# A change to a kernel

A Trainium2 kernel in Tile for eight cores. Each change is traced through the code before it is run; then its result is given, and at the end why.

## The inputs

From the reference program:

~~~python
D_MODEL = 2048
BATCH = 1
SEQ = 1024
DEPTH = 1
CHUNK = 64
N_META = 16
D_MIX = D_MODEL
POOL_WIDTH = D_MIX // 2
POOL_WINDOWS = (2, 4, 8, 16)
POOL_GROUP = POOL_WIDTH // len(POOL_WINDOWS)
ATTN_WIDTH = D_MIX - POOL_WIDTH
HEAD_DIM = 64
N_Q_HEADS = ATTN_WIDTH // HEAD_DIM
N_KV_HEADS = max(1, N_Q_HEADS // 8)
GQA_GROUP = N_Q_HEADS // N_KV_HEADS
KV_WIDTH = N_KV_HEADS * HEAD_DIM
WINDOW = 128
WINDOW_CHUNKS = WINDOW // CHUNK
EPS = 1e-6
NEG_INF = -1e30
IN_COLS = 2 * POOL_WIDTH + ATTN_WIDTH + 2 * KV_WIDTH + ATTN_WIDTH
SPLITS = [POOL_WIDTH,
          2 * POOL_WIDTH,
          2 * POOL_WIDTH + ATTN_WIDTH,
          2 * POOL_WIDTH + ATTN_WIDTH + KV_WIDTH,
          2 * POOL_WIDTH + ATTN_WIDTH + 2 * KV_WIDTH]
kernel_name = "hymba_pool_swa_sink_hybrid"
_drawn_inputs = setup_float32
def setup_float32(seed: int = 0) -> dict:
    key = jax.random.key(0)
    ks = jax.random.split(key, 10)
    f32 = jnp.float32
    x = jax.random.normal(ks[0], (BATCH, SEQ, D_MODEL), f32)
    meta_tokens = jax.random.normal(ks[1], (N_META, D_MODEL), f32)
    norm_g = 1.0 + 0.02 * jax.random.normal(ks[2], (DEPTH, D_MODEL), f32)
    w_in = jax.random.normal(ks[3], (DEPTH, D_MODEL, IN_COLS), f32) * D_MODEL ** -0.5
    pool_w = jax.random.normal(ks[4], (DEPTH, len(POOL_WINDOWS), POOL_GROUP, POOL_GROUP), f32) * POOL_GROUP ** -0.5
    pool_scale = 1.0 + 0.02 * jax.random.normal(ks[5], (DEPTH, POOL_WIDTH), f32)
    q_norm_g = 1.0 + 0.02 * jax.random.normal(ks[6], (DEPTH, HEAD_DIM), f32)
    k_norm_g = 1.0 + 0.02 * jax.random.normal(ks[7], (DEPTH, HEAD_DIM), f32)
    sinks = 0.5 * jax.random.normal(ks[8], (DEPTH, N_Q_HEADS), f32)
    w_out = jax.random.normal(ks[9], (DEPTH, D_MIX, D_MODEL), f32) * D_MIX ** -0.5
    return {"x": x, "meta_tokens": meta_tokens, "norm_g": norm_g, "w_in": w_in,
            "pool_w": pool_w, "pool_scale": pool_scale, "q_norm_g": q_norm_g,
            "k_norm_g": k_norm_g, "sinks": sinks, "w_out": w_out}
def setup_float32(seed=0):
    import zlib
    import numpy as np
    out = dict(_drawn_inputs(seed))
    spreads = {}
    factors = {'meta_tokens': 2.816,
     'norm_g': 5.44,
     'pool_scale': 7.857,
     'q_norm_g': 8.0,
     'k_norm_g': 8.0,
     'sinks': 8.0}
    for name, (base, spread) in spreads.items():
        noise = np.random.default_rng([zlib.crc32(name.encode()), seed]).standard_normal(out[name].shape)
        drawn = base * np.exp(spread * noise) if base else spread * noise
        out[name] = __import__('jax').numpy.asarray(drawn.astype(out[name].dtype))
    for name, factor in factors.items():
        out[name] = (out[name] * factor).astype(out[name].dtype)
    return out
def setup_inputs():
    return {k: jnp.asarray(v).astype(jnp.bfloat16) for k, v in setup_float32(0).items()}
~~~

## The kernel

This version passes the check below.

~~~python
import ml_dtypes
import numpy as np
import concourse.bass as bass
import concourse.tile as tile
from concourse import mybir
from concourse.replica_groups import (
    PhysicalAddress,
    get_dma_mask_from_physical,
    logical_to_physical_core_id,
)
BF = mybir.dt.bfloat16
F32 = mybir.dt.float32
ACT = mybir.ActivationFunctionType
ALU = mybir.AluOpType
AX = mybir.AxisListType
EPS = 1e-6
NEG = -1e30
WINDOWS = (2, 4, 8, 16)
P = 128
KW = 208
CBW = 354
KVINC = 16
SENT = 16 + 5 * 16 + 6 * 8
FILL = 2
def input_shard_spec():
    return {}
def peer(arm, rank):
    base = arm.logical - arm.logical % 8
    phys = logical_to_physical_core_id(base + rank, arm.node_id_4, trn_type="TRN2")
    return phys, PhysicalAddress.from_phys(phys, node_id=arm.node_id_4)
def engines(src, dst, taken, n):
    free = get_dma_mask_from_physical(src, dst) & ~taken
    mine = [e for e in range(16) if free >> e & 1][:n]
    assert len(mine) == n
    return sum(1 << e for e in mine)
def constants():
    cb = np.zeros((8, P, CBW), np.float32)
    i = np.arange(P)
    for pid in range(8):
        h, j = pid // 4, pid % 4
        w = WINDOWS[j]
        s = i[:, None]
        t = i[None, :]
        cb[pid, :, 0:128] = np.where((t >= s) & (t - s < w), 1.0 / w, 0.0) - (t == s)
        t = t[:, 0:16]
        cb[pid, :, 128:144] = np.where(t - (s - 128) < w, 1.0 / w, 0.0)
        if h == 0:
            halo = np.where((s >= 64) & (s < 80) & (t - (s - 80) < w), 1.0 / w, 0.0)
        else:
            halo = np.where((s < 64) & (t - (s - 64) < w), 1.0 / w, 0.0)
        cb[pid, :, 144:160] = halo
        cb[pid, 0:64, 160] = 1.0
        cb[pid, 64:128, 161] = 1.0
        cb[pid, 0, 162:290] = 1.0
        if h == 0:
            cb[pid, 0, 290:354] = NEG
    return cb.astype(ml_dtypes.bfloat16)
def kernel(tc, ins, outs):
    nc = tc.nc
    pid = nc.sync.partition_id()
    h = nc.sync.snap(pid // 4)
    j = nc.sync.snap(pid % 4)
    ckv = nc.sync.snap((pid % 2) * 128 + ((pid % 4) // 2) * 64 + 3072)
    x = ins["x"][0]
    meta = ins["meta_tokens"]
    w_in = ins["w_in"][0]
    w_out = ins["w_out"][0]
    out = outs[0][0]
    cb_d = nc.inline_tensor(constants(), name="cband")
    id_d = nc.inline_tensor(np.eye(P, dtype=np.float32).astype(ml_dtypes.bfloat16), name="cident")
    with (
        tc.sbuf_pool(name="sb", bufs=1) as sb,
        tc.sbuf_pool(name="wk", bufs=2) as wk,
        tc.psum_pool(name="pt", bufs=2) as pst,
        tc.psum_pool(name="pa", bufs=4) as psa,
        tc.psum_pool(name="ps", bufs=1) as pss,
    ):
        ident = sb.tile([P, P], BF, name="ident")
        ng_n = sb.tile([16, P], BF, name="ng_n")
        gqk = sb.tile([P, 2, 64], BF, name="gqk")
        sinkb = sb.tile([P, 4], BF, name="sinkb")
        psc = sb.tile([P, 256], BF, name="psc")
        pw = sb.tile([P, 2, 256], BF, name="pw")
        cb = sb.tile([P, CBW], BF, name="cb")
        xn = [[sb.tile([P, 1024], BF, name=f"xn{b}{c}") for c in range(2)] for b in range(4)]
        xh = sb.tile([80, 2048], BF, name="xh")
        xr = sb.tile([P, 4, 512], BF, name="xr")
        wkv = sb.tile([P, 16, 64], BF, name="wkv")
        wpv = [sb.tile([P, 4, 256], BF, name=f"wpv{i}") for i in range(4)]
        wq = [sb.tile([P, 8, 256], BF, name=f"wq{i}") for i in range(2)]
        wg = sb.tile([P, 16, 512], BF, name="wg")
        wo = sb.tile([P, 16, 512], BF, name="wo")
        zw = sb.tile([P, 512], BF, name="zw")
        def win(c0, n, k0=0, nk=16):
            return w_in[k0 * P : (k0 + nk) * P, bass.ds(c0, n)].rearrange("(k p) c -> p k c", p=P)
        nc.vector.memset(zw[:], 0.0)
        sy = nc.sync
        def load_x(b):
            for c in range(2):
                sy.dma_start(out=xn[b][c][:], in_=x[bass.ds(h * 512 + b * P, P), c * 1024 : c * 1024 + 1024])
        load_x(0)
        nc.scalar.dma_start(out=ident[:], in_=id_d[:, :])
        nc.scalar.dma_start(out=ng_n[:], in_=ins["norm_g"][0].rearrange("(k p) -> k p", p=P))
        load_x(1)
        for i in range(4):
            sy.dma_start(out=wpv[i][:], in_=win(j * 256, 256, i * 4, 4))
        load_x(2)
        sy.dma_start(out=wkv[:], in_=win(ckv, 64))
        load_x(3)
        sy.dma_start(out=xh[0:64, :], in_=x[bass.ds(h * 448, 64), :])
        sy.dma_start(out=xh[64:80, :], in_=meta[:, :])
        for i in range(2):
            sy.dma_start(out=wq[i][:], in_=win(j * 256 + 2048, 256, i * 8, 8))
        sy.dma_start(out=cb[:], in_=cb_d[bass.ds(pid, 1), :, :].rearrange("a p c -> (a p) c"))
        sy.dma_start(out=wg[:, :, 0:256], in_=win(j * 256 + 1024, 256))
        sy.dma_start(out=wg[:, :, 256:512], in_=win(j * 256 + 3328, 256))
        sy.dma_start(out=sinkb[:], in_=ins["sinks"][0, bass.ds(j * 4, 4)].partition_broadcast(P))
        sy.dma_start(out=psc[:], in_=ins["pool_scale"][0, bass.ds(j * 256, 256)].partition_broadcast(P))
        nc.scalar.dma_start(out=gqk[:, 0, :], in_=ins["q_norm_g"][0].partition_broadcast(P))
        nc.scalar.dma_start(out=gqk[:, 1, :], in_=ins["k_norm_g"][0].partition_broadcast(P))
        sy.dma_start(
            out=pw[:],
            in_=ins["pool_w"][0, bass.ds(j, 1)].rearrange("a (t p) d -> p (a t) d", p=P),
        )
        wps = psa.tile([P, 512], F32, name="acc")
        for i in range(7):
            nc.tensor.matmul(wps[:], zw[:, 0:128], zw[:], start=True, stop=True)
        gT = sb.tile([P, 16], F32, name="gT")
        gps = pst.tile([P, 1024], BF, name="tp")
        nc.tensor.transpose(gps[:, 0:16], ng_n[:], ident[0:16, 0:16])
        nc.vector.tensor_copy(gT[:], gps[:, 0:16])
        gvec = sb.tile([P, 64], F32, name="gvec")
        nsink = sb.tile([P, 4], F32, name="nsink")
        pws = sb.tile([P, 2, 256], BF, name="pws")
        mhalf = sb.tile([P, 16], F32, name="mhalf")
        nc.gpsimd.memset(mhalf[:], -0.5)
        kvm = sb.tile([P, 5, 64], BF, name="kvm")
        kvx = sb.tile([P, 2, 5, 64], BF, name="kvx")
        KN = sb.tile([P, 5, P], BF, name="KN")
        KTe = sb.tile([P, 4, KW], BF, name="KTe")
        KTo = sb.tile([P, 4, KW], BF, name="KTo")
        V1 = sb.tile([80, 4, 64], BF, name="V1")
        PV = [sb.tile([P, 256], BF, name=f"PV{b}") for b in range(4)]
        PVh = sb.tile([80, 256], BF, name="PVh")
        pvhT = sb.tile([P, 2, 80], BF, name="pvhT")
        Pm = [sb.tile([P, 4, KW], BF, name=f"Pm{i}") for i in range(2)]
        nc.gpsimd.memset(kvm[:, 4, :], 0.0)
        nc.gpsimd.memset(pvhT[:], 0.0)
        nc.gpsimd.memset(KTe[64:128, :, :], 0.0)
        nc.gpsimd.memset(KTo[0:64, :, :], 0.0)
        for i in range(2):
            nc.gpsimd.memset(Pm[i][0:64, :, 144:KW], 0.0)
            nc.gpsimd.memset(Pm[i][64:128, :, 0:64], 0.0)
        hTp = [sb.tile([P, 16, 256], BF, name=f"hT{i}") for i in range(2)]
        hT = [hTp[b // 2][:, :, b % 2 * P : b % 2 * P + P] for b in range(4)]
        hTh = sb.tile([P, 16, 80], BF, name="hTh")
        rs = sb.tile([P, 8], F32, name="rs")
        rsh = sb.tile([P, 8], F32, name="rsh")
        sqj = sb.tile([P, 2048], BF, name="sqj")
        qT = [sb.tile([P, 2, 256], BF, name=f"qT{i}") for i in range(2)]
        q2 = [sb.tile([P, 2, 256], BF, name=f"q2{i}") for i in range(2)]
        qrs = [sb.tile([P, 2, 4], F32, name=f"qrs{i}") for i in range(2)]
        al = [sb.tile([P, 4, 4, P], BF, name=f"al{b}") for b in range(4)]
        pieces = [(0, 0, 512), (1, 0, 512), (2, 0, 256), (2, 256, 256), (3, 0, 256), (3, 256, 256)]
        stl = [sb.tile([P, 2, 4, n], BF, name=f"stl{b}{c0}") for b, c0, n in pieces]
        mTs = sb.tile([P, 4, 512], BF, name="mTs")
        def prep_t(b, half):
            tp = pst.tile([P, 1024], BF, name="tp")
            for k in range(8):
                nc.tensor.transpose(tp[:, k * P : (k + 1) * P], xn[b][half][:, k * P : (k + 1) * P], ident[:])
            nc.vector.tensor_tensor(
                hT[b][:, half * 8 : half * 8 + 8, :],
                tp[:].rearrange("p (k t) -> p k t", t=P),
                gT[:, half * 8 : half * 8 + 8].unsqueeze(2).to_broadcast([P, 8, P]),
                op=ALU.mult,
            )
        ssq = {}
        def prep_sq(b):
            ss = wk.tile([P, 2], F32, name="ss")
            for half in range(2):
                nc.scalar.activation(sqj[:, 0:1024], xn[b][half][:], ACT.Square, accum_out=ss[:, half : half + 1])
            ssq[b] = ss
        def prep_rs(b):
            ss = ssq[b]
            s1 = wk.tile([P, 1], F32, name="s1")
            nc.vector.tensor_tensor(s1[:], ss[:, 0:1], ss[:, 1:2], op=ALU.add)
            ms = wk.tile([P, 1], F32, name="ms")
            nc.vector.tensor_scalar(ms[:], s1[:], 1.0 / 2048, EPS, op0=ALU.mult, op1=ALU.add)
            nc.gpsimd.tensor_tensor(rs[:, b : b + 1], ms[:], mhalf[:, 0:1], op=ALU.pow)
            nc.gpsimd.tensor_scalar(rsh[:, b : b + 1], rs[:, b : b + 1], 0.5, None, op0=ALU.mult)
        def halo_t(half):
            tp = pst.tile([P, 1024], BF, name="tp")
            for k in range(8):
                kk = half * 8 + k
                nc.tensor.transpose(tp[:, k * 80 : (k + 1) * 80], xh[:, kk * P : (kk + 1) * P], ident[0:80, 0:80])
            nc.vector.tensor_tensor(
                hTh[:, half * 8 : half * 8 + 8, :],
                tp[:, 0:640].rearrange("p (k t) -> p k t", t=80),
                gT[:, half * 8 : half * 8 + 8].unsqueeze(2).to_broadcast([P, 8, 80]),
                op=ALU.mult,
            )
        def halo_sq():
            ss = wk.tile([P, 2], F32, name="ss")
            nc.scalar.activation(sqj[0:80, :], xh[:], ACT.Square, accum_out=ss[0:80, 0:1])
            ssq[4] = ss
        def halo_rs():
            ms = wk.tile([P, 1], F32, name="ms")
            nc.vector.tensor_scalar(ms[0:80, :], ssq[4][0:80, 0:1], 1.0 / 2048, EPS, op0=ALU.mult, op1=ALU.add)
            nc.gpsimd.tensor_tensor(rs[0:80, 4:5], ms[0:80, :], mhalf[0:80, 0:1], op=ALU.pow)
        def mm_kv(b, acc):
            for k in range(16):
                nc.tensor.matmul(acc[:, 0:64], hT[b][:, k, :], wkv[:, k, :], start=(k == 0), stop=(k == 15))
        def ev_kv(b, acc):
            nc.scalar.activation(kvm[:, b, :], acc[:, 0:64], ACT.Copy, scale=rs[:, b : b + 1])
        def mm_pv(b, acc, i):
            for k in range(4 * i, 4 * i + 4):
                nc.tensor.matmul(acc[:, 0:256], hT[b][:, k, :], wpv[i][:, k % 4, :], start=(k == 0), stop=(k == 15))
        def ev_pv(b, acc):
            nc.scalar.activation(PV[b][:], acc[:, 0:256], ACT.Copy, scale=rs[:, b : b + 1])
        def halo():
            acc = psa.tile([P, 512], F32, name="acc")
            for k in range(16):
                nc.tensor.matmul(acc[0:80, 0:64], hTh[:, k, :], wkv[:, k, :], start=(k == 0), stop=(k == 15))
            nc.scalar.activation(kvm[0:80, 4, :], acc[0:80, 0:64], ACT.Copy, scale=rs[0:80, 4:5])
        def halo_pv():
            acc = psa.tile([P, 512], F32, name="acc")
            for c in range(2):
                for k in range(16):
                    nc.tensor.matmul(
                        acc[:, c * 32 : c * 32 + 32],
                        wpv[k // 4][:, k % 4, c * P : (c + 1) * P],
                        hTh[:, k, 48:80],
                        start=(k == 0),
                        stop=(k == 15),
                    )
            nc.vector.tensor_copy(pvhT[:, :, 48:80], acc[:, 0:64].rearrange("p (c t) -> p c t", t=32))
        def halo_pv2():
            tp = pst.tile([P, 1024], BF, name="tp")
            for c in range(2):
                nc.tensor.transpose(tp[0:80, c * P : (c + 1) * P], pvhT[:, c, :], ident[:])
            nc.scalar.activation(PVh[:], tp[0:80, 0:256], ACT.Copy, scale=rs[0:80, 4:5])
        def late_consts():
            nc.gpsimd.tensor_tensor(gvec[:], gqk[:, 0, :], gqk[:, 1, :], op=ALU.mult)
            nc.gpsimd.tensor_scalar(gvec[:], gvec[:], 0.125, None, op0=ALU.mult)
        def late_consts2():
            nc.gpsimd.tensor_scalar(nsink[:], sinkb[:], -1.0, None, op0=ALU.mult)
            nc.gpsimd.tensor_tensor(pws[:], pw[:], psc[:].unsqueeze(1).to_broadcast([P, 2, 256]), op=ALU.mult)
        def knorm():
            K = kvx[:, 0, :, :]
            ksq = wk.tile([P, 5, 64], F32, name="ksq")
            nc.vector.tensor_tensor(ksq[:], K, K, op=ALU.mult)
            kss = wk.tile([P, 5], F32, name="kss")
            nc.vector.tensor_reduce(kss[:], ksq[:], axis=AX.X, op=ALU.add)
            kms = wk.tile([P, 5], F32, name="kms")
            nc.vector.tensor_scalar(kms[:], kss[:], 1.0 / 64, EPS, op0=ALU.mult, op1=ALU.add)
            krs = wk.tile([P, 5], F32, name="krs")
            nc.gpsimd.tensor_tensor(krs[:], kms[:], mhalf[:, 0:5], op=ALU.pow)
            kt = wk.tile([P, 5, 64], F32, name="kt")
            nc.vector.tensor_tensor(kt[:], K, krs[:].unsqueeze(2).to_broadcast([P, 5, 64]), op=ALU.mult)
            for c in range(2):
                nc.vector.tensor_tensor(
                    KN[:, :, c * 64 : c * 64 + 64], kt[:], gvec[:].unsqueeze(1).to_broadcast([P, 5, 64]), op=ALU.mult
                )
        def kt_all():
            tp = pst.tile([P, 1024], BF, name="tp")
            for b in range(5):
                nc.tensor.transpose(tp[:, b * P : (b + 1) * P], KN[:, b, :], ident[:])
            tv = tp[:, 0:640].rearrange("p (b t) -> p b t", t=P)
            for KT, lo, cp in ((KTe, 0, nc.vector.tensor_copy), (KTo, 64, nc.scalar.copy)):
                r = slice(lo, lo + 64)
                cp(KT[r, :, 80:KW], tv[r, 0:4, :])
                cp(KT[r, 1:4, 0:64], tv[r, 0:3, 64:128])
                cp(KT[r, 0, 0:80], tv[r, 4, 0:80])
                cp(KT[r, 1:4, 64:80], tv[r, 4, 64:80].unsqueeze(1).to_broadcast([64, 3, 16]))
            nc.gpsimd.tensor_copy(V1[:, 0, :], kvx[0:80, 1, 4, :])
            nc.gpsimd.tensor_copy(V1[0:64, 1:4, :], kvx[64:128, 1, 0:3, :])
            nc.gpsimd.tensor_copy(V1[64:80, 1:4, :], kvx[64:80, 1, 4, :].unsqueeze(1).to_broadcast([16, 3, 64]))
        def qproj(i):
            acc = psa.tile([P, 512], F32, name="acc")
            for c in range(2):
                for k in range(16):
                    nc.tensor.matmul(
                        acc[:, c * 256 : c * 256 + 256],
                        wq[k // 8][:, k % 8, c * P : (c + 1) * P],
                        hTp[i][:, k, :],
                        start=(k == 0),
                        stop=(k == 15),
                    )
                    if k % 4 == 3 and (c, k) != (1, 15):
                        yield
            nc.scalar.copy(qT[i][:].rearrange("p c t -> p (c t)"), acc[:])
            nc.scalar.activation(q2[i][:].rearrange("p c t -> p (c t)"), acc[:], ACT.Square)
            yield
        def qnorm(i):
            acc = psa.tile([P, 512], F32, name="acc")
            for bb in range(2):
                for c in range(2):
                    o = bb * 4 + 2 * c
                    nc.tensor.matmul(
                        acc[:, o : o + 2], q2[i][:, c, bb * P : bb * P + P], cb[:, 160:162], start=True, stop=True
                    )
            rp = rs[:, 2 * i : 2 * i + 2].unsqueeze(2).to_broadcast([P, 2, 4])
            t1 = wk.tile([P, 2, 4], F32, name="t1")
            nc.vector.tensor_tensor(t1[:], acc[:, 0:8].rearrange("p (b h) -> p b h", h=4), rp, op=ALU.mult)
            t2 = wk.tile([P, 2, 4], F32, name="t2")
            nc.vector.tensor_tensor(t2[:], t1[:], rp, op=ALU.mult)
            t3 = wk.tile([P, 2, 4], F32, name="t3")
            nc.vector.tensor_scalar(t3[:], t2[:], 1.0 / 64, EPS, op0=ALU.mult, op1=ALU.add)
            t4 = wk.tile([P, 2, 4], F32, name="t4")
            nc.gpsimd.tensor_tensor(t4[:], t3[:], mhalf[:, 0:8].rearrange("p (b h) -> p b h", h=4), op=ALU.pow)
            nc.gpsimd.tensor_tensor(qrs[i][:], t4[:], rp, op=ALU.mult)
        G = {}
        def gates(b):
            acc = psa.tile([P, 512], F32, name="acc")
            for k in range(16):
                nc.tensor.matmul(acc[:], hT[b][:, k, :], wg[:, k, :], start=(k == 0), stop=(k == 15))
                if k % 2 == 1 and k < 15:
                    yield
            th = wk.tile([P, 512], F32, name="th")
            nc.scalar.activation(th[:], acc[:], ACT.Tanh, scale=rsh[:, b : b + 1])
            g = wk.tile([P, 512], F32, name="g", bufs=3)
            nc.vector.scalar_tensor_tensor(g[:], th[:], 1.0, acc[:], op0=ALU.add, op1=ALU.mult)
            G[b] = g
            yield
        sm = {}
        mixed = {}
        def scores(b):
            i, bb = b // 2, b % 2
            S = pss.tile([P, 4, 256], F32, name="S")
            for hd in range(4):
                KT = KTo if hd % 2 else KTe
                nc.tensor.matmul(
                    S[:, hd, 0:KW], qT[i][:, hd // 2, bb * P : bb * P + P], KT[:, b, :], start=True, stop=(b > 0)
                )
                if b == 0:
                    nc.tensor.matmul(S[:, hd, 0:64], cb[:, 162:290], cb[:, 290:354], start=False, stop=True)
            rng = ((slice(0, 64), slice(0, 144)), (slice(64, 128), slice(64, KW)))
            nmx = wk.tile([P, 4], F32, name="nmx")
            for r, cs in rng:
                nc.vector.tensor_reduce(nmx[r, :], S[r, :, cs], axis=AX.X, op=ALU.max, negate=True)
            nmq = wk.tile([P, 4], F32, name="nmq")
            nc.vector.tensor_tensor(nmq[:], nmx[:], qrs[i][:, bb, :], op=ALU.mult)
            nm = wk.tile([P, 4], F32, name="nm")
            nc.vector.tensor_tensor(nm[:], nmq[:], nsink[:], op=ALU.min)
            es = wk.tile([P, 4], F32, name="es")
            nc.vector.tensor_tensor(es[:], nm[:], nsink[:], op=ALU.subtract)
            ese = wk.tile([P, 4], F32, name="ese")
            den = wk.tile([P, 4], F32, name="den")
            pm = Pm[b % 2]
            for hd in range(4):
                for r, cs in rng:
                    nc.scalar.activation(
                        pm[r, hd, cs],
                        S[r, hd, cs],
                        ACT.Exp,
                        bias=nm[r, hd : hd + 1],
                        scale=qrs[i][r, bb, hd : hd + 1],
                        accum_out=den[r, hd : hd + 1],
                    )
            nc.scalar.activation(ese[:], es[:], ACT.Exp)
            sm[b] = (pm, den, ese)
        def pool_a(b):
            dps = psa.tile([P, 512], F32, name="acc")
            for c in range(2):
                cs = slice(c * P, (c + 1) * P)
                nc.tensor.matmul(dps[:, cs], PV[b][:, cs], cb[:, 0:128], start=True, stop=False)
                if b == 0:
                    nc.tensor.matmul(dps[:, c * P : c * P + 16], PVh[:, cs], cb[0:80, 144:160], start=False, stop=True)
                else:
                    nc.tensor.matmul(dps[:, c * P : c * P + 16], PV[b - 1][:, cs], cb[:, 128:144], start=False, stop=True)
            dT = wk.tile([P, 256], BF, name="dT")
            nc.vector.tensor_copy(dT[:], dps[:, 0:256])
            return dT
        def pool_b(b, dT):
            mps = psa.tile([P, 512], F32, name="acc")
            for c in range(2):
                nc.tensor.matmul(mps[:, 0:256], dT[:, c * P : (c + 1) * P], pws[:, c, :], start=(c == 0), stop=(c == 1))
            mx = wk.tile([P, 512], BF, name="mixed")
            nc.vector.scalar_tensor_tensor(
                mx[:, 0:256], mps[:, 0:256], rsh[:, b : b + 1], G[b][:, 0:256], op0=ALU.mult, op1=ALU.mult
            )
            mixed[b] = mx
        gr = {}
        def pt_a(b):
            pm, den, ese = sm[b]
            tp = pst.tile([P, 1024], BF, name="tp")
            for hd in range(4):
                nc.tensor.transpose(tp[0:80, hd * P : (hd + 1) * P], pm[:, hd, 0:80], ident[:])
                nc.tensor.transpose(tp[:, 512 + hd * P : 512 + (hd + 1) * P], pm[:, hd, 80:KW], ident[:])
            pt = wk.tile([P, 2, 512], BF, name="pt")
            nc.scalar.copy(pt[0:80, 0, :], tp[0:80, 0:512])
            den2 = wk.tile([P, 4], F32, name="den2")
            nc.vector.tensor_tensor(den2[:], den[:], ese[:], op=ALU.add)
            rd = wk.tile([P, 4], F32, name="rd")
            nc.vector.reciprocal(rd[:], den2[:])
            rd2 = wk.tile([P, 4], F32, name="rd2")
            nc.vector.tensor_scalar(rd2[:], rd[:], rsh[:, b : b + 1], None, op0=ALU.mult)
            nc.vector.tensor_copy(pt[:, 1, :], tp[:, 512:1024])
            grd = wk.tile([P, 4, 64], F32, name="grd")
            nc.vector.tensor_tensor(
                grd[:],
                G[b][:, 256:512].rearrange("p (h d) -> p h d", d=64),
                rd2[:].unsqueeze(2).to_broadcast([P, 4, 64]),
                op=ALU.mult,
            )
            gr[b] = grd
            return pt
        def pt_b(b, pt):
            ops = psa.tile([P, 512], F32, name="acc")
            for hd in range(4):
                hs = slice(hd * P, (hd + 1) * P)
                nc.tensor.matmul(ops[:, hd * 64 : hd * 64 + 64], pt[0:80, 0, hs], V1[:, b, :], start=True, stop=False)
                nc.tensor.matmul(ops[:, hd * 64 : hd * 64 + 64], pt[:, 1, hs], kvx[:, 1, b, :], start=False, stop=True)
            mx = mixed[b]
            nc.vector.tensor_tensor(
                mx[:, 256:512], ops[:, 0:256], gr[b][:].rearrange("p h d -> p (h d)"), op=ALU.mult
            )
        def mix_t(b, lo=0, hi=4):
            tq = pst.tile([P, 1024], BF, name="tp")
            for c in range(lo, hi):
                nc.tensor.transpose(tq[:, c * P : (c + 1) * P], mixed[b][:, c * P : (c + 1) * P], ident[:])
            nc.vector.tensor_copy(mTs[:, b, lo * P : hi * P], tq[:, lo * P : hi * P])
        with tc.collective(
            replica_groups=[list(range(8))],
            sems=15,
            shared_outs=[kvx[:]] + [a[:] for a in al] + [s[:] for s in stl],
        ) as cc:
            def transfer(arm, ph, r, taken, n, src, dst, sem):
                pd, pa = peer(arm, r)
                m = engines(ph, pd, taken, n)
                return m, bass.RemoteDMATransfer(
                    dma_engine_mask=m,
                    src=src,
                    dst=bass.Dst(dst, rid=pa.rid, pnc=pa.pnc, write_sem=sem.sem),
                )
            def send_kv():
                for arm in tc.SwitchCoreId([mybir.EngineType.Pool], n=512):
                    me = arm.logical % 8
                    ph, _ = peer(arm, me)
                    tr, taken = [], 0
                    for r in (me, me ^ 1):
                        m, t = transfer(arm, ph, r, taken, 8, kvm[:], kvx[:, me % 2, :, :], cc.sems[10])
                        taken |= m
                        tr.append(t)
                    cc.remote_dma_fused(tr, local_sem=cc.sems[13])
                cc.wait_inc(cc.sems[10], KVINC, acquire=[kvx[:]], expected_ns=3500)
            def send_mix(b, lo=0, hi=4):
                sem = cc.sems[14] if hi == 2 else cc.sems[b]
                for arm in tc.SwitchCoreId([mybir.EngineType.Pool], n=512):
                    me = arm.logical % 8
                    ph, _ = peer(arm, me)
                    tr, taken = [], 0
                    sl = me % 4
                    for n in range(4):
                        r = me // 4 * 4 + (me % 4 + n) % 4
                        dst = al[b][:, sl, lo:hi, :].rearrange("p a t -> p (a t)")
                        m, t = transfer(arm, ph, r, taken, 4, mTs[:, b, lo * P : hi * P], dst, sem)
                        taken |= m
                        tr.append(t)
                    cc.remote_dma_fused(tr, local_sem=cc.sems[13])
                cc.wait_inc(sem, 16, acquire=[al[b][:, :, lo:hi, :]], expected_ns=3500)
            def send_out(i, sem, last):
                src = stl[i][:, 0, 0, :]
                for arm in tc.SwitchCoreId([mybir.EngineType.Pool], n=512):
                    me = arm.logical % 8
                    if me == 0:
                        cc.wait_inc(sem, 56, acquire=[stl[i][:]])
                    else:
                        ph, _ = peer(arm, me)
                        _, t = transfer(arm, ph, 0, 0, 8, src, stl[i][:, me // 4, me % 4, :], sem)
                        cc.remote_dma_fused([t], local_sem=cc.sems[13])
                    if last:
                        cc.wait_inc(
                            cc.sems[13],
                            SENT if me else SENT - 8 * len(pieces),
                            acquire_for_writing=[kvm[:], mTs[:]] + ([t_[:, 0, 0, :] for t_ in stl] if me else []),
                            block_collective=True,
                        )
            def wrow(jj, c):
                return jj * 2 + c if c < 2 else 8 + jj * 2 + (c - 2)
            order = [(jj, c) for g in ((0, 1), (2, 3)) for jj in range(4) for c in g]
            def ph2_mm(b, acc, c0, n, part):
                for i in part:
                    jj, c = order[i]
                    nc.tensor.matmul(
                        acc[:, 0:n],
                        al[b][:, jj, c, :],
                        wo[:, wrow(jj, c), c0 : c0 + n],
                        start=(i == 0),
                        stop=(i == 15),
                    )
                    if i % 2 == 1 and i < 15:
                        yield
            def ph2_out(b, acc, c0, n):
                i = pieces.index((b, c0, n))
                nc.vector.tensor_tensor(stl[i][:, 0, 0, :], acc[:, 0:n], xr[:, b, c0 : c0 + n], op=ALU.add)
                send_out(i, cc.sems[4 + i], i == len(pieces) - 1)
            def phase2(b, c0=0, n=512):
                acc = psa.tile([P, 512], F32, name="acc")
                yield from ph2_mm(b, acc, c0, n, range(16))
                ph2_out(b, acc, c0, n)
                yield
            def run(g):
                for _ in g:
                    pass
            with tc.manual_schedule(engines={mybir.EngineType.PE, mybir.EngineType.Activation, mybir.EngineType.DVE, mybir.EngineType.Pool}):
                def acc_t():
                    return psa.tile([P, 512], F32, name="acc")
                for b in range(2):
                    prep_t(b, 0)
                    prep_t(b, 1)
                    prep_sq(b)
                late_consts()
                a0, a1 = acc_t(), acc_t()
                mm_pv(0, a0, 0)
                mm_pv(0, a0, 1)
                prep_rs(0)
                mm_pv(1, a1, 0)
                mm_pv(1, a1, 1)
                prep_rs(1)
                mm_pv(0, a0, 2)
                mm_pv(0, a0, 3)
                ev_pv(0, a0)
                mm_pv(1, a1, 2)
                mm_pv(1, a1, 3)
                ev_pv(1, a1)
                prep_t(2, 0)
                prep_t(2, 1)
                prep_sq(2)
                for b in range(2):
                    a0 = acc_t()
                    mm_kv(b, a0)
                    ev_kv(b, a0)
                prep_rs(2)
                prep_t(3, 0)
                a2 = acc_t()
                mm_pv(2, a2, 0)
                mm_pv(2, a2, 1)
                prep_t(3, 1)
                prep_sq(3)
                mm_pv(2, a2, 2)
                mm_pv(2, a2, 3)
                ev_pv(2, a2)
                halo_t(0)
                halo_sq()
                a2 = acc_t()
                mm_kv(2, a2)
                ev_kv(2, a2)
                halo_t(1)
                prep_rs(3)
                halo_rs()
                a3 = acc_t()
                mm_kv(3, a3)
                ev_kv(3, a3)
                halo()
                send_kv()
                a3 = acc_t()
                for i in range(4):
                    mm_pv(3, a3, i)
                ev_pv(3, a3)
                halo_pv()
                run(qproj(0))
                halo_pv2()
                late_consts2()
                knorm()
                nc.gpsimd.tensor_copy(wo[0:1, 0, 0:1], kvx[0:1, 0, 0, 0:1])
                nc.gpsimd.tensor_copy(xr[0:1, 0, 0:1], kvx[0:1, 0, 0, 0:1])
                sy.dma_start(
                    out=xr[:],
                    in_=x[bass.ds(h * 512, 512), bass.ds(j * 512, 512)].rearrange("(b p) c -> p b c", p=P),
                )
                sy.dma_start(out=wo[:], in_=w_out[:, bass.ds(j * 512, 512)].rearrange("(k p) c -> p k c", p=P))
                def filler():
                    for b in range(2):
                        yield from gates(b)
                    yield from qproj(1)
                    for i, _ in enumerate(gates(2)):
                        if i == 2:
                            qnorm(1)
                        yield
                    g3, p0 = gates(3), phase2(0)
                    for g, n in ((g3, 5), (p0, 8), (g3, 3)):
                        for _ in range(n):
                            yield next(g)
                    yield from phase2(1)
                    for b, c0, n in pieces[2:4]:
                        yield from phase2(b, c0, n)
                fl = filler()
                def take(n):
                    for _ in range(n):
                        next(fl, None)
                take(2)
                qnorm(0)
                take(4)
                kt_all()
                take(3)
                scores(0)
                take(2)
                dT = pool_a(0)
                take(3)
                take(10)
                for b in range(4):
                    pt = pt_a(b)
                    pool_b(b, dT)
                    if b < 3:
                        scores(b + 1)
                        take(3)
                        pt_b(b, pt)
                        dT = pool_a(b + 1)
                        take(3)
                        mix_t(b)
                        send_mix(b)
                        take(2)
                    else:
                        take(3)
                        pt_b(b, pt)
                        mix_t(b, 0, 2)
                        send_mix(b, 0, 2)
                        take(2)
                        mix_t(b, 2, 4)
                        send_mix(b, 2, 4)
                run(fl)
                accs = [acc_t() for _ in range(2)]
                for part in (range(8), range(8, 16)):
                    for (b, c0, n), acc in zip(pieces[4:], accs):
                        run(ph2_mm(b, acc, c0, n, part))
                        if part[0]:
                            ph2_out(b, acc, c0, n)
        with tc.If(pid == 0):
            for i, (b, c0, n) in enumerate(pieces):
                for hh in range(2):
                    r0 = hh * 512 + b * 128
                    nc.sync.dma_start(
                        out=out[r0 : r0 + 128, :].rearrange("p (j c) -> p j c", c=512)[:, :, c0 : c0 + n],
                        in_=stl[i][:, hh, :, :],
                    )
~~~

## The check

Each version is built for the chip and then run in the instruction-level simulator with its race detector on. The run must end, and the outputs must be finite and agree with the reference within bounds. A version can fail by a data race, a semaphore race, a deadlock, NaN or inf, wrong values, a read of memory that it has not written, or a refusal by the build. The simulator fills memory that was never written with NaN and refuses most reads of bytes that still belong to an earlier tile. Tile gives a tile its slot at its first write; tiles of one tag take their slots in the order in which the code first writes them, while other ready work may be reordered; a deadlock over slots is found when the kernel is built.

## Change 1, to the kernel above

~~~diff
--- before.py
+++ after.py
@@ -18,7 +18,7 @@
 WINDOWS = (2, 4, 8, 16)
 P = 128
 KW = 208
-CBW = 354
+CBW = 162 + 2 * 208
 KVINC = 16
 SENT = 16 + 5 * 16 + 6 * 8
 FILL = 2
@@ -51,9 +51,12 @@
         cb[pid, :, 144:160] = halo
         cb[pid, 0:64, 160] = 1.0
         cb[pid, 64:128, 161] = 1.0
-        cb[pid, 0, 162:290] = 1.0
-        if h == 0:
-            cb[pid, 0, 290:354] = NEG
+        for b in range(2):
+            o = 162 + b * KW
+            cb[pid, 0:64, o + 144 : o + KW] = NEG
+            cb[pid, 64:128, o : o + 64] = NEG
+            if b == 0 and h == 0:
+                cb[pid, :, o : o + 64] = NEG
     return cb.astype(ml_dtypes.bfloat16)
 def kernel(tc, ins, outs):
     nc = tc.nc
@@ -148,9 +151,6 @@
         nc.gpsimd.memset(pvhT[:], 0.0)
         nc.gpsimd.memset(KTe[64:128, :, :], 0.0)
         nc.gpsimd.memset(KTo[0:64, :, :], 0.0)
-        for i in range(2):
-            nc.gpsimd.memset(Pm[i][0:64, :, 144:KW], 0.0)
-            nc.gpsimd.memset(Pm[i][64:128, :, 0:64], 0.0)
         hTp = [sb.tile([P, 16, 256], BF, name=f"hT{i}") for i in range(2)]
         hT = [hTp[b // 2][:, :, b % 2 * P : b % 2 * P + P] for b in range(4)]
         hTh = sb.tile([P, 16, 80], BF, name="hTh")
@@ -159,13 +159,19 @@
         sqj = sb.tile([P, 2048], BF, name="sqj")
         qT = [sb.tile([P, 2, 256], BF, name=f"qT{i}") for i in range(2)]
         q2 = [sb.tile([P, 2, 256], BF, name=f"q2{i}") for i in range(2)]
-        qrs = [sb.tile([P, 2, 4], F32, name=f"qrs{i}") for i in range(2)]
+        nqrs = [sb.tile([P, 2, 4], F32, name=f"nqrs{i}") for i in range(2)]
         al = [sb.tile([P, 4, 4, P], BF, name=f"al{b}") for b in range(4)]
         pieces = [(0, 0, 512), (1, 0, 512), (2, 0, 256), (2, 256, 256), (3, 0, 256), (3, 256, 256)]
         stl = [sb.tile([P, 2, 4, n], BF, name=f"stl{b}{c0}") for b, c0, n in pieces]
         mTs = sb.tile([P, 4, 512], BF, name="mTs")
+        stt = {}
         def prep_t(b, half):
-            tp = pst.tile([P, 1024], BF, name="tp")
+            if b == 1:
+                if half == 0:
+                    stt["S"] = pss.tile([P, 2, 1024], BF, name="S")
+                tp = stt["S"][:, half, :]
+            else:
+                tp = pst.tile([P, 1024], BF, name="tp")
             for k in range(8):
                 nc.tensor.transpose(tp[:, k * P : (k + 1) * P], xn[b][half][:, k * P : (k + 1) * P], ident[:])
             nc.vector.tensor_tensor(
@@ -308,7 +314,7 @@
             nc.vector.tensor_scalar(t3[:], t2[:], 1.0 / 64, EPS, op0=ALU.mult, op1=ALU.add)
             t4 = wk.tile([P, 2, 4], F32, name="t4")
             nc.gpsimd.tensor_tensor(t4[:], t3[:], mhalf[:, 0:8].rearrange("p (b h) -> p b h", h=4), op=ALU.pow)
-            nc.gpsimd.tensor_tensor(qrs[i][:], t4[:], rp, op=ALU.mult)
+            nc.gpsimd.scalar_tensor_tensor(nqrs[i][:], t4[:], -1.0, rp, op0=ALU.mult, op1=ALU.mult)
         G = {}
         def gates(b):
             acc = psa.tile([P, 512], F32, name="acc")
@@ -330,33 +336,34 @@
             for hd in range(4):
                 KT = KTo if hd % 2 else KTe
                 nc.tensor.matmul(
-                    S[:, hd, 0:KW], qT[i][:, hd // 2, bb * P : bb * P + P], KT[:, b, :], start=True, stop=(b > 0)
+                    S[:, hd, 0:KW], qT[i][:, hd // 2, bb * P : bb * P + P], KT[:, b, :], start=True, stop=True
                 )
-                if b == 0:
-                    nc.tensor.matmul(S[:, hd, 0:64], cb[:, 162:290], cb[:, 290:354], start=False, stop=True)
-            rng = ((slice(0, 64), slice(0, 144)), (slice(64, 128), slice(64, KW)))
-            nmx = wk.tile([P, 4], F32, name="nmx")
-            for r, cs in rng:
-                nc.vector.tensor_reduce(nmx[r, :], S[r, :, cs], axis=AX.X, op=ALU.max, negate=True)
-            nmq = wk.tile([P, 4], F32, name="nmq")
-            nc.vector.tensor_tensor(nmq[:], nmx[:], qrs[i][:, bb, :], op=ALU.mult)
             nm = wk.tile([P, 4], F32, name="nm")
-            nc.vector.tensor_tensor(nm[:], nmq[:], nsink[:], op=ALU.min)
+            ese = wk.tile([P, 4], F32, name="ese")
             es = wk.tile([P, 4], F32, name="es")
-            nc.vector.tensor_tensor(es[:], nm[:], nsink[:], op=ALU.subtract)
-            ese = wk.tile([P, 4], F32, name="ese")
             den = wk.tile([P, 4], F32, name="den")
             pm = Pm[b % 2]
+            mo = 162 if b == 0 else 162 + KW
             for hd in range(4):
-                for r, cs in rng:
-                    nc.scalar.activation(
-                        pm[r, hd, cs],
-                        S[r, hd, cs],
-                        ACT.Exp,
-                        bias=nm[r, hd : hd + 1],
-                        scale=qrs[i][r, bb, hd : hd + 1],
-                        accum_out=den[r, hd : hd + 1],
-                    )
+                nc.vector.tensor_tensor_reduce(
+                    out=S[:, hd, 0:KW],
+                    in0=S[:, hd, 0:KW],
+                    in1=cb[:, mo : mo + KW],
+                    scale=nqrs[i][:, bb, hd : hd + 1],
+                    scalar=nsink[:, hd : hd + 1],
+                    op0=ALU.add,
+                    op1=ALU.min,
+                    accum_out=nm[:, hd : hd + 1],
+                )
+                nc.scalar.activation(
+                    pm[:, hd, :],
+                    S[:, hd, 0:KW],
+                    ACT.Exp,
+                    bias=nm[:, hd : hd + 1],
+                    scale=-1.0,
+                    accum_out=den[:, hd : hd + 1],
+                )
+            nc.vector.tensor_tensor(es[:], nm[:], nsink[:], op=ALU.subtract)
             nc.scalar.activation(ese[:], es[:], ACT.Exp)
             sm[b] = (pm, den, ese)
         def pool_a(b):
@@ -375,11 +382,10 @@
             mps = psa.tile([P, 512], F32, name="acc")
             for c in range(2):
                 nc.tensor.matmul(mps[:, 0:256], dT[:, c * P : (c + 1) * P], pws[:, c, :], start=(c == 0), stop=(c == 1))
-            mx = wk.tile([P, 512], BF, name="mixed")
+            mx = mixed[b]
             nc.vector.scalar_tensor_tensor(
                 mx[:, 0:256], mps[:, 0:256], rsh[:, b : b + 1], G[b][:, 0:256], op0=ALU.mult, op1=ALU.mult
             )
-            mixed[b] = mx
         gr = {}
         def pt_a(b):
             pm, den, ese = sm[b]
@@ -397,7 +403,7 @@
             nc.vector.tensor_scalar(rd2[:], rd[:], rsh[:, b : b + 1], None, op0=ALU.mult)
             nc.vector.tensor_copy(pt[:, 1, :], tp[:, 512:1024])
             grd = wk.tile([P, 4, 64], F32, name="grd")
-            nc.vector.tensor_tensor(
+            nc.gpsimd.tensor_tensor(
                 grd[:],
                 G[b][:, 256:512].rearrange("p (h d) -> p h d", d=64),
                 rd2[:].unsqueeze(2).to_broadcast([P, 4, 64]),
@@ -411,7 +417,8 @@
                 hs = slice(hd * P, (hd + 1) * P)
                 nc.tensor.matmul(ops[:, hd * 64 : hd * 64 + 64], pt[0:80, 0, hs], V1[:, b, :], start=True, stop=False)
                 nc.tensor.matmul(ops[:, hd * 64 : hd * 64 + 64], pt[:, 1, hs], kvx[:, 1, b, :], start=False, stop=True)
-            mx = mixed[b]
+            mx = wk.tile([P, 512], BF, name="mixed")
+            mixed[b] = mx
             nc.vector.tensor_tensor(
                 mx[:, 256:512], ops[:, 0:256], gr[b][:].rearrange("p h d -> p (h d)"), op=ALU.mult
             )
@@ -601,11 +608,12 @@
                 take(10)
                 for b in range(4):
                     pt = pt_a(b)
+                    if b < 3:
+                        scores(b + 1)
+                    take(3)
+                    pt_b(b, pt)
                     pool_b(b, dT)
                     if b < 3:
-                        scores(b + 1)
-                        take(3)
-                        pt_b(b, pt)
                         dT = pool_a(b + 1)
                         take(3)
                         mix_t(b)
@@ -613,10 +621,8 @@
                         take(2)
                     else:
                         take(3)
-                        pt_b(b, pt)
                         mix_t(b, 0, 2)
                         send_mix(b, 0, 2)
-                        take(2)
                         mix_t(b, 2, 4)
                         send_mix(b, 2, 4)
                 run(fl)
~~~

### Trace

1. Hunks in order.
 - `CBW` becomes 162 + 416 = 578. `constants()` puts two mask planes in columns 162:370 and 370:578.
 - The four `Pm` memsets go.
 - `qrs` becomes `nqrs`.
 - `prep_t(1, ...)` takes a bf16 `S` tile in pool `pss`.
 - `qnorm` ends with a Pool `scalar_tensor_tensor`.
 - `scores` drops the second matmul and the max/min chain, for a per-head `tensor_tensor_reduce` in place in PSUM and one Exp per head.
 - `mixed` is first written in `pt_b`, and `pool_b` reuses it.
 - `grd` moves to Pool.
 - The last loop is reordered, and a `take(2)` goes.

2. Mask constants. Is the mask the old range rule? Old: rows 0:64 used columns 0:144, rows 64:128 used 64:208. New, plane b at `o = 162 + b * KW`: rows 0:64 get NEG in 144:208, rows 64:128 in 0:64. For `b == 0 and h == 0`, all rows get NEG in 0:64, which the old rank-one matmul gave. `mo` is 162 for b = 0 and 370 otherwise; 370 + 208 = 578, the end of the tile. The `cb` DMA moves the whole row, so every column is written. Columns 160:162 are untouched. The equivalence holds.

3. Removed memsets. Does `pt_a` read unwritten `Pm` bytes? It transposes `pm[:, hd, 0:80]` and `pm[:, hd, 80:KW]`. The new Exp writes `pm[:, hd, :]`, all 128 rows and 208 columns, for heads 0 to 3. Masked cells must come out 0: see step 5.
 The masked parts of S must also be finite, as they are now read. `KT` columns 80:208 come from blocks 0 to 3, 0:80 of block 0 from halo block 4, and 0:64 and 64:80 of blocks 1 to 3 from `tv`. The other partition half is zeroed. Every column of both operands is written before the matmul.

4. `prep_t(1)` in PSUM. Does the borrowed tile fit? [P,2,1024] bf16 is 4096 bytes, two banks; [P,4,256] fp32 is also 4096. Pools: 2 banks of `tp`, 4 of `acc`, 2 of `S`, eight in all, as before. Each half is one 2 KiB bank, with eight 128-column even runs, so the Trainium skill's rule that a bf16 transpose writes pairs into words is met. The slot's readers are two DVE multiplies at the start; `scores(0)` writes the next `S` much later. No open wait remains on that slot.

5. Arithmetic. With out = (in0 + in1) · scale, reduced by min from `scalar`: out = -qrs·(S + mask), and nm = min(nsink, min(out)), which is the old `nm`, since the minimum of -qrs·S is -qrs·max S for positive qrs. Exp takes `scale=-1.0` and `bias=nm`: exp(qrs·S + nm), the old value. Masked: out is about 1e30·qrs, finite in fp32, and the exponent is hugely negative, giving 0; `den` adds 0. `es = nm - nsink` is now issued after the loop, when all four `nm` columns exist. The exact order of scale and op0 in `tensor_tensor_reduce`, and whether `scale` may be a [P,1] operand, is not printed; the operand forms are consistent with that formula.

6. Legality. Does the reduce break a PSUM rule? The Trainium skill on PSUM allows one PSUM tensor input per VectorE instruction, with pointer scalars not counted; only `in0` is in PSUM. The output is fp32 in PSUM, a 4-byte write. Two pointer scalars, `nqrs` and `nsink`, are both fp32, as one dtype register requires. `accum_out` is fp32. Writing over `in0` elementwise keeps the same address pattern, and with a PSUM operand no 2-port split applies. The Pool `scalar_tensor_tensor` and `grd` touch only SBUF (`t4`, `rs`, `G`, `rd2`), so Pool's lack of PSUM access does not matter.

7. Bank conflicts. Heads 0 and 1 share one bank. After DVE reduces head 0, ACT reads it while DVE could start head 1 in that bank. Both touch the one tile `S`, and same-bank pairs of two engines within a tensor are serialised, giving DVE 0, ACT 0, DVE 1, ACT 1. Each head's matmul is a single start/stop group, so a later start in the bank only clears bits and no accumulation is lost. Order is enforced and costs only time.

8. `mixed`. Is `mixed[b]` set before `pool_b`? Loop order is `pt_a`, `scores(b+1)`, `take(3)`, `pt_b`, `pool_b`. `pt_b` writes 256:512, `pool_b` 0:256, and `mix_t` reads afterwards, also for b = 3. With two slots, tile 2 needs `mix_t(0)` done, which is earlier in order.

9. Filler count by yields. gates 0 and 1 take 1-16, `qproj(1)` 17-24, gates(2) 25-32, g3 33-37, p0 38-45, g3 46-48. Before the loop 2+4+3+2+3+10 = 24 are consumed.
 - b = 0: 27 after the first take, which includes `qnorm(1)`; then 30, 32.
 - b = 1: 35, 38, 40. `scores(2)` reads `nqrs[1]`, written in b = 0.
 - b = 2: 43, 46, 48. G[3] exists before `pt_a(3)`.
 - b = 3: 51, 54, then `run(fl)`.

10. Slots of `acc`. Could four slots jam? From yield 33 to 48 g3 holds one and from 38 to 45 p0 holds one. `pt_b`, `pool_b` and `pool_a` need one each in passing; each is released by a DVE read issued right behind it, in the same order. Two free slots suffice: `pool_a(3)` waits only for the DVE read of `ops(2)`. Nothing in that DVE chain waits on a later PE instruction. A strict rotation would already have jammed the old order, where the fourth `acc` after g3 is `pool_b(2)`, still ahead of g3's last read.
 `g` has 3 slots: G[3] needs G[0], whose readers `grd(0)` and `pool_b(0)` lie in b = 0.

11. Pool queue. Does `grd` behind waits close a cycle? If `wait_inc` sits on Pool, `grd(b+1)` follows the wait for mix(b). Peers send mix(b) from their own earlier work, before any `grd(b+1)`. Core 0's wait of 56 for piece 0 lies in b = 2, before its mix(2) send; the other cores' piece-0 sends need only mix(0) and mix(1), which core 0 has sent. No cycle forms. Sends stay 5 mix calls and 6 pieces, so `SENT` holds.

12. Space and names. `cb` grows by 448 bytes while `nmx` and `nmq` go. A rough SBUF total is near 196 KiB against about 208, more than 5 KiB clear. No `qrs` reader is left.

13. Weighing. No certain fault was found. The riskiest access is the in-place `tensor_tensor_reduce` on `S` with a pointer scale: step 6 closes its operand rules, and `bias=nm[:, hd : hd + 1]` with `scale=-1.0` matches its result. What stays open is the builder's treatment of that instruction, which could refuse it. The forecast is a pass.

Verdict before the run: it passes the check (chance of passing: 75 in 100).

### Result

The version was refused by the build.

~~~text
ValueError: I-1156: Engine Pool is invalid for TensorScalarPtr instruction. Must be DVE. A scalar_tensor_tensor runs only on the Vector engine (DVE), and the compiler refuses the program. Use nc.vector.scalar_tensor_tensor
~~~

## Trying a fix

The message says that a `TensorScalarPtr` instruction was given to engine Pool, and that `scalar_tensor_tensor` runs only on the Vector engine. The change wrote one such call on Pool, the last line of `qnorm`: `nc.gpsimd.scalar_tensor_tensor(nqrs[i][:], t4[:], -1.0, rp, op0=ALU.mult, op1=ALU.mult)`. It replaced a Pool `tensor_tensor`, so that the product of `t4` and `rp` would also take the minus sign. Step 6 checked only that its operands lie in SBUF. The other two calls of this kind, in `gates` and `pool_b`, are already on `nc.vector`; the other Pool arithmetic is `tensor_tensor` and `tensor_scalar`. The repair has to supply the same negated product on a legal engine. Moving the call to `nc.vector` keeps it as one instruction and needs no additional tile.

~~~diff
--- before.py
+++ after.py
@@ -315,5 +315,5 @@
             t4 = wk.tile([P, 2, 4], F32, name="t4")
             nc.gpsimd.tensor_tensor(t4[:], t3[:], mhalf[:, 0:8].rearrange("p (b h) -> p b h", h=4), op=ALU.pow)
-            nc.gpsimd.scalar_tensor_tensor(nqrs[i][:], t4[:], -1.0, rp, op0=ALU.mult, op1=ALU.mult)
+            nc.vector.scalar_tensor_tensor(nqrs[i][:], t4[:], -1.0, rp, op0=ALU.mult, op1=ALU.mult)
         G = {}
         def gates(b):
~~~

The only Pool `scalar_tensor_tensor` is gone and its formula is unchanged. DVE now waits for the Pool `pow` into `t4`, which itself needs only the earlier DVE write of `t3` and Pool work already issued, so no cycle appears. No tile or semaphore count changes. The remaining risk is a fault hidden behind this refusal: `tensor_tensor_reduce` in `scores`, with its pointer `scale`, its order of operations and its in-place PSUM output. A pass is more likely than not. Chance of passing: 66 in 100.

The patched version passed the check.

The pass confirms that the Pool call was the fault and that the in-place `tensor_tensor_reduce` builds and agrees with the reference within bounds. The patched version was not run on a chip. The patch cures the fault for the check and keeps all else of the change; it gives up only Pool as the engine for this product. A Pool `tensor_tensor` followed by a Pool `tensor_scalar` by -1.0 would be another place to mend.

## Why change 1 failed

The rule comes from the message: the build accepts a `scalar_tensor_tensor` only on the Vector engine, wherever its operands lie. Before the change, `qnorm` ended with a plain Pool `tensor_tensor`, and both `scalar_tensor_tensor` calls, in `gates` and `pool_b`, were on `nc.vector`, so the kernel never met this rule.

On a chip. The build refuses this version, so no program exists and nothing reaches a chip.

The trace in hindsight. Step 6 fell short as a check of legality. Its sentence "The Pool `scalar_tensor_tensor` and `grd` touch only SBUF" is true, and so Pool's lack of PSUM access does not matter. But only the memory was checked. That Pool accepts the instruction at all was assumed.

The printed code gave a warning. Every other Pool compute call is a `memset`, `tensor_copy`, `tensor_tensor` or `tensor_scalar`. This one was a new pairing of engine and instruction, which called for a check of its own.

Step 13 put the remaining doubt on the in-place `tensor_tensor_reduce`. The patched version keeps that call, so it was not the fault.

Step 11 reasoned "If `wait_inc` sits on Pool". By default `cc.wait_inc` executes nothing and holds no engine; in this kernel only the one with `block_collective=True` is a Pool wait. Its finding that no cycle forms stands, and the patched version ran to its end. The yield counts of step 9 and the 448 bytes of step 12 recount correctly.

To carry over. When a change puts an instruction on an engine where the kernel has not used it, check that the engine accepts that instruction, apart from whether it can reach the operands' memory. Here a `scalar_tensor_tensor` on Pool was refused although every operand lay in SBUF.
